# A change to a kernel

A Trainium2 kernel in raw Bass. Each change is traced through the code before it is run; then its result is given, and at the end why.

## The inputs

From the reference program:

~~~python
D_MODEL = 2048
BATCH = 1
SEQ = 512
DEPTH = 1
ATTN_HEAD_DIM = 128
ATTN_WIDTH = D_MODEL // 2
N_ATTN_HEADS = ATTN_WIDTH // ATTN_HEAD_DIM
POOL_WIDTH = D_MODEL // 4
POOL_WINDOWS = (2, 4, 8, 16)
POOL_GROUP = POOL_WIDTH // len(POOL_WINDOWS)
LRU_WIDTH = D_MODEL // 4
N_LRU_BLOCKS = 4
LRU_BLOCK = LRU_WIDTH // N_LRU_BLOCKS
LRU_C = 8.0
CONV_WIDTH = 4
N_IDX_HEADS = 16
IDX_DIM = 64
TOPK_MAX = 256
QUERY_BLOCK = 128
N_BUCKETS = 32
MAX_DISTANCE = 128
MLP_HIDDEN = 4 * D_MODEL
NORM_EPS = 1e-6
COLUMN_SIZES = (ATTN_WIDTH, ATTN_WIDTH, ATTN_WIDTH, N_IDX_HEADS * IDX_DIM, IDX_DIM,
                N_IDX_HEADS, POOL_WIDTH, LRU_WIDTH, LRU_WIDTH)
IN_WIDTH = 3 * ATTN_WIDTH + N_IDX_HEADS * IDX_DIM + IDX_DIM + N_IDX_HEADS + POOL_WIDTH + 2 * LRU_WIDTH
kernel_name = 'hybrid_dsa_pool_rglru_block'
~~~

The reference program's inputs, by name, type and shape:

~~~text
x: float32 [1, 512, 2048]
c: float32 [1, 2048]
positions: int32 [1, 512]
rel_bias: float32 [32, 8]
w_mod: float32 [1, 2048, 12288]
b_mod: float32 [1, 12288]
g_pre_mix: float32 [1, 2048]
g_post_mix: float32 [1, 2048]
g_pre_mlp: float32 [1, 2048]
g_post_mlp: float32 [1, 2048]
w_in: float32 [1, 2048, 5712]
pool_w: float32 [1, 4, 128, 128]
pool_scale: float32 [1, 512]
conv_w: float32 [1, 4, 512]
conv_b: float32 [1, 512]
gate_r_w: float32 [1, 4, 128, 128]
gate_r_b: float32 [1, 512]
gate_i_w: float32 [1, 4, 128, 128]
gate_i_b: float32 [1, 512]
lru_lambda: float32 [1, 512]
g_attn_out: float32 [1, 1024]
g_pool_out: float32 [1, 512]
g_lru_out: float32 [1, 512]
w_out: float32 [1, 2048, 2048]
w_mlp_up: float32 [1, 2048, 8192]
w_mlp_down: float32 [1, 8192, 2048]
~~~

## The kernel

This version passes the check below. Parts that the changes do not touch are left out, as marked.

~~~python
from contextlib import ExitStack
import numpy as np
import concourse.bass as bass
from concourse import mybir
F32 = mybir.dt.float32
F32R = mybir.dt.float32r
BF16 = mybir.dt.bfloat16
I32 = mybir.dt.int32
ALU = mybir.AluOpType
ACT = mybir.ActivationFunctionType
AXX = mybir.AxisListType.X
P = 128
D = 2048
T = 512
KD = D // P
TT = T // P
HEADS, HD = 8, 128
AW = HEADS * HD
IH, ID = 16, 64
GW = 512
CT = GW // P
TOPK = min(256, T // 4)
ROUNDS = TOPK // 8
HIDDEN = 4 * D
# ... lines 25 to 35 left out
RING = 4
STEP_SLOTS = 12
KS = 2
SG = KD // KS
G_KW, G_QI, G_LRU, G_GATE, G_POOL, G_K, G_Q, G_V = 0, 1, 3, 4, 5, 6, 8, 10
PROJ_GROUPS = 12
PROJ_SLABS = PROJ_GROUPS * SG
OUT_SLABS = TT * SG
MLP0 = PROJ_SLABS + OUT_SLABS
CHUNK = 1024
STEPS = HIDDEN // CHUNK
HT = CHUNK // P
UPG, DNG = CHUNK // 512, D // 512
DS = HT // KS
STEP_SLABS = UPG * SG + DNG * DS
SHIFT1, SCALE1, GATE1, SHIFT2, SCALE2, GATE2 = range(6)
# ... lines 52 to 76 stand in the diff
GROUP_OF = {"s0": 1, "s1": 1} | {f"g{g}": g for g in range(2, PROJ_GROUPS)} | {f"out{d}": PROJ_GROUPS + d for d in range(TT)}
CONV_DONE, U_ARG, SCANNED, GELU_ARG, LRU_DONE, POOL_DIFF, SQ_SUMMED = range(1, 8)
BRANCH_SQ = 10
KW = ID + IH
# ... lines 81 to 93 left out
def freed(who, n):
    return sum(who in by for _, by in STAGES[:n])
# ... lines 96 to 119 left out
def build(nc, x, x_turned, columns_in, positions, pos_columns, w_mod_first, w_mod, w_in, w_key,
# ... lines 121 to 124 left out
    w_mod_d, w_in_d, w_out_d = rows(w_mod), rows(w_in), rows(w_out)
# ... lines 126 to 130 left out
    with ExitStack() as ctx:
        def sb(name, shape, dt):
            return ctx.enter_context(nc.sbuf_tensor(name, shape, dt))
        def sem(name):
            return ctx.enter_context(nc.semaphore(name))
# ... lines 136 to 139 left out
        ones = sb("ones", [P, P], F32)
# ... lines 141 to 150 left out
        c_act = sb("c_act", [P, KD], F32)
        c_tmp = sb("c_tmp", [P, KD], F32)
        mod = sb("mod", [P, 6, KD], F32)
        mul = sb("mul", [P, 2, KD], F32)
# ... lines 155 to 165 left out
        def at(kb, name, shape, dt):
            with ExitStack() as e:
                if kb:
                    e.enter_context(nc.sbuf_tensor(f"below_{name}", [P, int(kb * 256)], F32))
                return e.enter_context(nc.sbuf_tensor(name, shape, dt))
# ... lines 171 to 185 left out
        acc_a = at(124, "acc_a", [P, D], F32)
        acc_b = at(12, "acc_b", [P, D], F32)
        mod_slabs = [at(kb, f"mod_slab{i}", [P, D], F32) for i, kb in enumerate((132, 140))]
# ... lines 189 to 233 left out
        x_in = [at(kb, f"x_in{t}", [P, D], F32) for t, kb in enumerate((20, 28, 4, 12))]
        y1 = at(36, "y1", [P, TT, D], F32)
        g1_bc = at(68, "g1_bc", [P, D], F32)
        slab_0 = at(4, "slab_0", [P, D], F32)
# ... lines 238 to 244 stand in the diff
        h2_lo = at(116, "h2_lo", [P, KD, T], F32R)
        y2 = at(20, "y2", [P, TT, D], F32)
        u2_hi = at(52, "u2_hi", [P, HT, T], F32R)
        u2_lo = at(68, "u2_lo", [P, HT, T], F32R)
# ... lines 249 to 254 stand in the diff
        def bank(stage, b):
            return psum[:, 4 * (stage % 2) + b, :]
        raw_landed = [sem(f"raw_landed{i}") for i in range(RING)]
        hi_ready, lo_pool, lo_dve, slab_used = sem("hi_ready"), sem("lo_pool"), sem("lo_dve"), sem("slab_used")
        stage_done, act_freed, dve_freed = sem("stage_done"), sem("act_freed"), sem("dve_freed")
        dve_chain, act_chain, pool_chain = sem("dve_chain"), sem("act_chain"), sem("pool_chain")
        ident_ready, cols_in, pos_in, x_landed = sem("ident_ready"), sem("cols_in"), sem("pos_in"), [sem(f"x_landed{t}") for t in range(TT)]
        mod_landed, mod_step = [sem(f"mod_landed{i}") for i in range(2)], sem("mod_step")
        ring_landed, ring_used = [sem(f"ring_landed{i}") for i in range(4)], sem("ring_used")
        rows_copied, cols_done = sem("rows_copied"), sem("cols_done")
        c_ready, start_done, xsq_ready, xsum_done, xn_ready, xrows_ready, xall_done = sem("c_ready"), sem("start_done"), sem("xsq_ready"), sem("xsum_done"), sem("xn_ready"), sem("xrows_ready"), sem("xall_done")
        bias_done, bias_copied, key_copied = sem("bias_done"), sem("bias_copied"), sem("key_copied")
        start_ready = sem("start_ready")
        consts, blk_ready, reach_ready = sem("consts"), sem("blk_ready"), sem("reach_ready")
        step_dve, step_pool, step_used = sem("step_dve"), sem("step_pool"), sem("step_used")
        bias_stored = [sem(f"bias_stored{i}") for i in range(2)]
        vec_ready, c_tanh, diag_ready = sem("vec_ready"), sem("c_tanh"), sem("diag_ready")
        root_ready, rinv_ready = sem("root_ready"), sem("rinv_ready")
        mul_ready, h_hi_ready, h_ready = sem("mul_ready"), sem("h_hi_ready"), sem("h_ready")
        turned, turned_used = sem("turned"), sem("turned_used")
        act_hi = sem("act_hi")
        idx_ready, widx_copied = sem("idx_ready"), sem("widx_copied")
        relu_ready, relu_used, score_done = sem("relu_ready"), sem("relu_used"), sem("score_done")
        gates_in, pool_in = sem("gates_in"), sem("pool_in")
        branch_act, branch_dve = sem("branch_act"), sem("branch_dve")
        out_squared, tile_done = sem("out_squared"), sem("tile_done")
        mask_done, gate_col, gate_stored, g_landed = sem("mask_done"), sem("gate_col"), sem("gate_stored"), sem("g_landed")
        bias_landed = [sem(f"bias_landed{i}") for i in range(BM_SLOTS)]
        bm_ready = sem("bm_ready")
        qk_hi, q_lo_ready, k_lo_ready = sem("qk_hi"), sem("q_lo_ready"), sem("k_lo_ready")
        s_done, max_ready, exp_ready, probs_ready, pt_done, pt_hi_ready, pt_lo_ready = (
            sem("s_done"), sem("max_ready"), sem("exp_ready"), sem("probs_ready"), sem("pt_done"),
            sem("pt_hi_ready"), sem("pt_lo_ready"))
        pv_done, o_ready, sq_ready, sq_used = sem("pv_done"), sem("o_ready"), sem("sq_ready"), sem("sq_used")
# ... lines 289 to 294 stand in the diff
            def __init__(self, eng, counter):
                self.eng, self.counter, self.n = eng, counter, 0
# ... lines 297 to 302 left out
            def link(self, instruction):
                self.put(instruction)
                self.wait()
# ... lines 306 to 319 left out
        def wait_lo(eng, s):
            if s < PROJ_SLABS:
                eng.wait_ge(lo_pool, s + 1)
            else:
                eng.wait_ge(lo_dve, s - PROJ_SLABS + 1)
        def wait_stage(eng, name):
            if name in GROUP_OF:
                eng.wait_ge(slab_used, SG * (GROUP_OF[name] + 1))
            else:
                counted = [k for k, _ in STAGES if k not in GROUP_OF]
                eng.wait_ge(stage_done, counted.index(name) + 1)
        def tile_finished(eng, t):
            if t < TT - 1:
                eng.wait_ge(tile_done, t + 1)
            else:
                wait_stage(eng, "out3")
        def cols(name):
            n, width = COLUMN[name]
            return col[:, n:n + width]
        def store_gate(eng, k):
            with nc.allow_non_contiguous_dma(reason="2048 elements"):
                eng.dma_start(gate_s[k:k + 1, :].rearrange("a (r p) -> p (a r)", p=P),
                              mod[:, (2, 5)[k], :]).then_inc(gate_stored, 16)
        block = ctx.enter_context(nc.Block())
        @block.sync
        def _(sp):
            def load_slab(s):
                if s >= RING:
                    wait_lo(sp, s - RING)
                src, n = slab_source(s)
                sp.dma_start(raw[:, s % RING, :, 0:n], src).then_inc(raw_landed[s % RING], 16)
            def load_mod(g):
                j, k = divmod(g, KD)
                dst, slot, _ = mod_slot(g)
                if g >= MOD_EARLY + 2:
                    sp.wait_ge(mod_step, g - MOD_EARLY - 1)
                else:
                    sp.wait_ge(ring_used, MOD_EARLY)
                m = MOD_ORDER[j] - 2
                sp.dma_start(dst, w_mod_d[:, k, D * m:D * (m + 1)]).then_inc(mod_landed[slot], 16)
# ... lines 360 to 367 left out
            for b in range(MOD_BLOCKS):
                for q in range(4):
                    load_ring(4 * b + q)
                load_slab(2 * b)
                load_slab(2 * b + 1)
            for s in range(2 * SG - 2, PROJ_SLABS):
                for g in mods_beside(s):
                    load_mod(g)
                load_slab(s + 2)
                if s == 2 * SG + 2:
# ... lines 378 to 386 stand in the diff
                        sp.dma_start(gates_w[:, k, :, :], w.rearrange("a g c d -> c (a g) d")).then_inc(gates_in, 16)
                if s == 44:
                    sp.wait_ge(gate_col, 1)
                    store_gate(sp, 0)
                if s == 50:
                    sp.dma_start(pool_ws[:], pool_w.rearrange("a g c d -> c (a g) d")).then_inc(pool_in, 16)
            load_slab(PROJ_SLABS + 2)
            load_slab(PROJ_SLABS + 3)
            wait_stage(sp, "g11")
            for it in range(HEADS * TT):
                if it >= BM_SLOTS:
                    sp.wait_ge(max_ready, it - BM_SLOTS + 1)
                sp.dma_start(bm[:, it % BM_SLOTS, :], bias_h[it // TT][:, it % TT, :]).then_inc(bias_landed[it % BM_SLOTS], 16)
            for s in range(PROJ_SLABS, MLP0):
                k = s - PROJ_SLABS
                if s + RING < MLP0:
                    load_slab(s + RING)
# ... lines 404 to 407 left out
                    sp.dma_start(g1_bc[:], gate_s[0:1, :].to_broadcast([P, D])).then_inc(g_landed, 16)
# ... lines 409 to 420 stand in the diff
                sp.wait_ge(lo_dve, i * STEP_SLABS + wait_count)
                if local < UPG * SG:
                    g, j = divmod(local, SG)
                    src = w_up_d[:, KS * j:KS * j + KS, bass.ds(i * CHUNK + 512 * g, 512)]
                else:
# ... lines 426 to 432 stand in the diff
                if local == RING - 1:
# ... lines 434 to 444 stand in the diff
                sp.wait_ge(x1_stored[t], 16)
            sp.wait_ge(slab_used, MLP0 + STEP_SLABS * (STEPS - 1) + UPG * SG)
            sp.dma_start(x1_in[:], x1_s).then_inc(x1_back, 16)
            for k in range(2 * TT):
                t, half = k // 2, slice(D // 2 * (k % 2), D // 2 * (k % 2) + D // 2)
                sp.wait_ge(final_ready, k + 1)
                sp.dma_start(out_d[:, t, half], x1_in[:, t, half]).then_inc(out_stored, 16)
# ... lines 452 to 455 left out
        def _(pool):
# ... lines 457 to 521 left out
            for it in range(HEADS * TT):
                b = bm[:, it % BM_SLOTS, :]
                pool.wait_ge(bias_landed[it % BM_SLOTS], 16 * (it // BM_SLOTS + 1))
                nc.gpsimd.tensor_tensor(b, b, mask[:, it % TT, :], ALU.add).then_inc(bm_ready, 1)
# ... lines 526 to 533 left out
                squares_of(hd)
            pool.wait_ge(turned, KD)
# ... lines 536 to 541 stand in the diff
                if n >= 2:
                    if freed("A", n - 1):
                        pe.wait_ge(act_freed, freed("A", n - 1))
                    if freed("D", n - 1):
                        pe.wait_ge(dve_freed, freed("D", n - 1))
            def three(o, a_hi, a_lo, b_hi, b_lo, first, last):
                nc.tensor.matmul(o, a_hi, b_hi, start=first, stop=False)
                nc.tensor.matmul(o, a_hi, b_lo, start=False, stop=False)
                return nc.tensor.matmul(o, a_lo, b_hi, start=False, stop=last)
            def weights(slot, j, cols):
                return w_hi[:, slot, j, cols], w_lo[:, slot, j, cols]
            def features_out(stage, slot, j, act, kt, first, last_, tiles=4):
                for b in range(tiles):
                    last = three(bank(stage, b), *weights(slot, j, slice(P * b, P * b + P)),
                                 act[0][:, kt, :], act[1][:, kt, :], first, last_)
                return last
# ... lines 558 to 563 left out
            def group(g, stage, emit, act, ready=None, tile=lambda n: n, **how):
                begin(stage)
                for j in range(SG):
                    s = g * SG + j
                    wait_lo(pe, s)
                    for k in range(KS):
# ... lines 570 to 572 left out
                        last = emit(stage, s % RING, k, act, tile(n), n == 0, n == KD - 1, **how)
                    last.then_inc(slab_used, 1)
            def mod_sum(j):
# ... lines 576 to 582 stand in the diff
                last.then_inc(stage_done, 1)
            def transposed(o, src, kt):
                for t in range(TT):
                    last = nc.tensor.matmul(o[:, P * t:P * t + P], src[:, t, P * kt:P * kt + P], diag[:, t, :],
# ... lines 587 to 621 left out
            def first_slabs(b):
                for s, stage, tiles in ((2 * b, STAGE["s0"], 1), (2 * b + 1, STAGE["s1"], 4)):
                    wait_lo(pe, s)
                    for k in range(KS):
                        kt = KS * b + k
                        pe.wait_ge(h_ready, kt + 1)
                        for t in range(tiles):
                            cols = slice(0, KW) if tiles == 1 else slice(P * t, P * t + P)
# ... lines 630 to 669 left out
            for m in range(TT * IH // 4):
                if m == 0:
                    pe.wait_ge(idx_ready, 1 + IH // 4)
                elif dots_of(4 * m)[1] == IH // 2:
                    pe.wait_ge(idx_ready, 1 + IH // 2)
# ... lines 675 to 687 left out
            for k, name in enumerate(("rgate", "igate")):
                n = STAGE[name]
                begin(n)
                for b in range(CT):
                    last = nc.tensor.matmul(bank(n, b), gates_w[:, k, b, :], xc[:, b, :], start=True, stop=True)
                last.then_inc(stage_done, 1)
            mod_sum(3)
# ... lines 695 to 701 stand in the diff
            begin(n)
            pe.wait_ge(pool_in, 16)
            pe.wait_ge(branch_dve, POOL_DIFF)
            for b in range(CT):
                last = nc.tensor.matmul(bank(n, b), pool_ws[:, b, :], (pool_b, pool_c)[b % 2][:, b, PAD:], start=True,
                                        stop=True)
            last.then_inc(stage_done, 1)
            group(G_V, STAGE["g10"], tokens_out, h)
# ... lines 710 to 716 left out
            pe.wait_ge(act_freed, freed("A", STAGE["ssq"] + 1))
# ... lines 718 to 727 left out
            def transpose_of(it):
                if it == 0:
                    pe.wait_ge(act_freed, freed("A", STAGE["g11"] + 1))
                    pe.wait_ge(dve_freed, freed("D", STAGE["g11"] + 1))
# ... lines 732 to 738 left out
            def values_of(pair):
                hd, half = divmod(pair, TT // 2)
# ... lines 741 to 743 left out
                cols = slice(HD * hd, HD * hd + HD)
# ... lines 745 to 749 left out
            def square_sum(hd):
                pe.wait_ge(sq_ready, hd + 1)
                nc.tensor.matmul(psum[:, SQ_BANK, :], ones[:], attn_sq[:], start=hd == 0, stop=hd == HEADS - 1).then_inc(sq_used, 1)
# ... lines 753 to 767 left out
            for d in range(TT):
                if d < TT - 1:
# ... lines 770 to 776 stand in the diff
                for tiles, slabs in [(range(TT), range(half))] + [(tiles, range(half, SG)) for tiles in TILE_ORDER]:
                    for j in slabs:
                        s = (PROJ_GROUPS + d) * SG + j
                        wait_lo(pe, s)
                        for k in range(KS * j, KS * j + KS):
                            last = tokens_out(n, s % RING, k % KS, (m_hi, m_lo), out_tile(k), k == 0, k == KD - 1, tiles)
                        if j == SG - 1 and tiles is not TILE_ORDER[-1]:
                            last.then_inc(tile_done, len(tiles))
                        elif j < half or tiles is TILE_ORDER[-1]:
                            last.then_inc(slab_used, 1)
            n0, a0, d0 = len(STAGES), freed("A", len(STAGES)), freed("D", len(STAGES))
            pe.wait_ge(act_freed, a0)
            pe.wait_ge(dve_freed, d0)
            def turn_x1(kt):
# ... lines 791 to 797 stand in the diff
                            pe.wait_ge(dve_freed, i * DNG + (d0 - UPG + 1 + u))
                        elif u < 2 * UPG:
                            pe.wait_ge(act_freed, i * UPG + (a0 + 1 + u - UPG))
                        else:
                            pe.wait_ge(dve_freed, i * DNG + (d0 + u - 2 * UPG + 1))
                    elif u == 0:
                        pe.wait_ge(diag_ready, TT)
                        for kt in range(4):
# ... lines 806 to 811 stand in the diff
                        local = first + j
                        pe.wait_ge(lo_dve, i * STEP_SLABS + (MLP0 - PROJ_SLABS + local + 1))
                        for k in range(KS):
                            kt = KS * j + k
# ... lines 816 to 822 stand in the diff
                                last = tokens_out(n0 + u, local % RING, k, (u2_hi, u2_lo), kt, kt == 0, kt == nk - 1)
                        last.then_inc(slab_used, 1)
                        if first_step and u == 0:
                            for kt in range(KS * j + 4, min(KS * j + 4 + KS, KD)):
                                turn_x1(kt)
            def last_stage(i):
                u = UPG + DNG - 1
                pe.wait_ge(dve_freed, i * DNG + (d0 + u - 2 * UPG + 1))
                for tiles in TILE_ORDER:
                    for kt in range(HT):
                        local = UPG * SG + DS * (DNG - 1) + kt // KS
                        if tiles is TILE_ORDER[0]:
                            pe.wait_ge(lo_dve, i * STEP_SLABS + (MLP0 - PROJ_SLABS + local + 1))
                        last = tokens_out(n0 + u, local % RING, kt % KS, (u2_hi, u2_lo), kt, kt == 0, kt == HT - 1, tiles)
                    last.then_inc(tile_done, len(tiles))
# ... lines 838 to 844 stand in the diff
            ch = Chain(act, act_chain)
            def split(s):
                act.wait_ge(raw_landed[s % RING], 16 * (s // RING + 1))
                if s >= RING:
                    act.wait_ge(slab_used, s - RING + 1)
                r, hi = raw[:, s % RING, :, :], w_hi[:, s % RING, :, :]
# ... lines 851 to 863 left out
            def h_high(sub, k, src, dst):
                nc.scalar.activation(dst[:, k, :], src, ACT.Identity, bias=mod[:, (1, 4)[sub], k:k + 1],
                                     scale=mul[:, sub, k:k + 1]).then_inc(h_hi_ready, 1)
# ... lines 867 to 869 left out
            nc.scalar.activation(c_tmp[:], cols("c"), ACT.Tanh, scale=0.5).then_inc(c_tanh, 1)
# ... lines 871 to 930 left out
            for m in range(TT * IH // 4):
                done(f"dots{m}")
                for b in range(4):
# ... lines 934 to 936 left out
                    nc.scalar.activation(relu[:, k % 2, :], bank(STAGE[f"dots{m}"], b), ACT.Relu).then_inc(relu_ready, 1)
# ... lines 938 to 978 left out
            act.wait_ge(mod_step, MOD_PROJ)
# ... lines 980 to 986 stand in the diff
            copy_out("g9", lambda b: q_t[:, 4 + b, :], scale=HD ** -0.5)
            act.wait_ge(mask_done, TT)
            done("poolmm")
            n = STAGE["poolmm"]
            for b in range(CT):
                ch.put(nc.scalar.activation(pool_o[:, b, :], bank(n, b), ACT.Copy, scale=cols("pool_scale")[:, b:b + 1]))
# ... lines 993 to 1001 left out
            for g in (10, 11):
# ... lines 1003 to 1009 left out
                for b in range(TT):
                    c0 = 512 * (g - 10)
                    nc.scalar.activation(v_hi[:, b, c0:c0 + 512], bank(STAGE[f"g{g}"], b), ACT.Copy).then_inc(act_hi, 1)
# ... lines 1013 to 1025 left out
            def pt_split(it):
                act.wait_ge(pt_done, it + 1)
                pair, half = divmod(it, 2)
# ... lines 1029 to 1064 left out
            n0 = len(STAGES)
            def split_mlp(i, local):
                act.wait_ge(raw_landed[local % RING], i * (16 * STEP_SLABS // RING) + 16 * ((MLP0 + local) // RING + 1))
                act.wait_ge(slab_used, i * STEP_SLABS + (MLP0 + local - RING + 1))
                nc.scalar.activation(w_hi[:, local % RING, :, :], raw[:, local % RING, :, :], ACT.Copy).then_inc(hi_ready, 1)
            def x1_squares(t):
                act.wait_ge(x1_ready, t + 1)
                ch.link(squares(y1[:, t, :], slab_1[:], stat[:, 0, 4 + t:5 + t]))
            for d in range(TT):
# ... lines 1074 to 1076 left out
                for t in range(TT):
# ... lines 1078 to 1082 left out
                    squares(bank(STAGE[f"out{d}"], t), sq_out[:], stat[:, 3 + d, t:t + 1]).then_inc(out_squared, 1)
# ... lines 1084 to 1103 left out
            def up_stage(i, u):
                act.wait_ge(slab_used, i * STEP_SLABS + (MLP0 + SG * (u + 1)))
                for b in range(4):
                    if not isinstance(i, int) or 4 * u + b >= 2:
                        act.wait_ge(up_used, i * HT + (4 * u + b - 1))
                    nc.scalar.activation(u_relu[:, b % 2, :], bank(n0 + u, b), ACT.Relu).then_inc(up_relu, 1)
                act.wait_ge(up_relu, i * HT + (4 * u + 4))
                act.sem_inc(act_freed, 1)
            def mlp_step(i, begin):
                for local in range(STEP_SLABS):
                    if local >= begin:
                        split_mlp(i, local)
                    if local in (SG + 2, 2 * SG + 2):
                        up_stage(i, (local - 2) // SG - 1)
# ... lines 1118 to 1131 left out
        def _(dve):
# ... lines 1133 to 1136 left out
            def free():
                ch.wait()
                dve.sem_inc(dve_freed, 1)
            def rsqrt(v_src, n, dst, scale, tmp, root=None):
                root = stat[:, 1, 0:n] if root is None else root
                v = stat[:, 7, 0:n]
                ch.link(V.tensor_scalar(v, v_src, scale, EPS, ALU.mult, ALU.add))
                ch.link(V.reciprocal(dst, root))
                ch.link(V.tensor_tensor(tmp, dst, dst, ALU.mult))
                ch.link(V.tensor_tensor(tmp, tmp, v, ALU.mult))
                ch.link(V.tensor_scalar(tmp, tmp, -0.5, 1.5, ALU.mult, ALU.add))
# ... lines 1148 to 1159 stand in the diff
                    V.tensor_scalar(acc[:], slab, c_act[:, k:k + 1], None, ALU.mult).then_inc(mod_step, 1)
                else:
                    dve.wait_ge(mod_step, g - MOD_EARLY)
                    V.scalar_tensor_tensor(acc[:], slab, c_act[:, k:k + 1], acc[:], ALU.mult, ALU.add).then_inc(mod_step, 1)
            dve.wait_ge(cols_in, 16)
            lam = cols("lam")
# ... lines 1166 to 1187 left out
            V.tensor_copy(c_pad[:, :, 0], c_act[:]).then_inc(c_ready, 1)
# ... lines 1189 to 1203 left out
            def mod_columns(b):
# ... lines 1205 to 1208 left out
                V.scalar_tensor_tensor(mul[:, 0, k], mod[:, 0, k], 1.0, cols("g_pre1")[:, k], ALU.add, ALU.mult).then_inc(mul_ready, 1)
                dve.wait_ge(mul_ready, b + 1)
            e_, z, z2, sp_ = lam_t[:, 1, :], lam_t[:, 3, :], lam_t[:, 4, :], lam_t[:, 5, :]
            def softplus():
# ... lines 1213 to 1217 left out
                ch.link(V.tensor_scalar(sp_, z2, 1.0 / 17, 1.0 / 15, ALU.mult, ALU.add))
                for odd in (13, 11, 9, 7, 5, 3, 1):
                    ch.link(V.tensor_tensor(sp_, sp_, z2, ALU.mult))
                    ch.link(V.tensor_scalar(sp_, sp_, 1.0 / odd, None, ALU.add))
                ch.link(V.tensor_tensor(sp_, sp_, z, ALU.mult))
                ch.link(V.scalar_tensor_tensor(sp_, sp_, 2.0, lam_t[:, 2, :], ALU.mult, ALU.add))
                ch.link(V.tensor_scalar(sp_, sp_, -LRU_C / 4, None, ALU.mult))
            def mod_out(j):
# ... lines 1226 to 1238 stand in the diff
                for b in banks:
                    ch.put(V.tensor_copy(dst[:, 4 * n + b, :], bank(STAGE[name], b)))
                free()
            def scaled_identity(first, end, at_):
                for t in range(first, end):
                    V.tensor_scalar(diag[:, t, :], ident[:], stat[:, 2, at_ + t:at_ + t + 1], None, ALU.mult).then_inc(diag_ready, 1)
            def h_low(sub, k, src, hi, lo):
                ch.link(V.tensor_scalar(h_full[:, k % 2, :], src, mul[:, sub, k:k + 1], mod[:, (1, 4)[sub], k:k + 1],
# ... lines 1247 to 1281 left out
            def beside_to(s, upto):
                while s < upto:
                    beside(s)
                    s += 1
                return s
            def low(dst, stage, b, hi, signal, n_hi):
                dve.wait_ge(act_hi, n_hi)
                V.tensor_tensor(dst, bank(stage, b), hi.bitcast(F32), ALU.subtract).then_inc(signal, 1)
# ... lines 1290 to 1296 left out
            V.tensor_tensor(ki_lo[0][0:ID, :], psum[0:ID, KI_BANK, :], ki_hi[0][0:ID, :].bitcast(F32),
                            ALU.subtract).then_inc(idx_ready, 1)
            dve.wait_ge(idx_ready, 1)
            dve.sem_inc(dve_freed, 1)
            for g in (1, 2):
                s = beside_to(s, SG * (g + 1) + (3 if g == 2 else 0))
                done("s1" if g == 1 else "g2")
                for b in range(4):
                    k = 4 * (g - 1) + b
                    low(qi_lo[:, k, :], STAGE["s1" if g == 1 else "g2"], b, qi_hi[:, k, :], idx_ready, 2 + k)
                dve.wait_ge(idx_ready, 1 + 4 * g)
                dve.sem_inc(dve_freed, 1)
            done("widx")
            for t in range(TT):
                ch.put(V.tensor_scalar(w_idx[:, t, :], bank(STAGE["widx"], 0)[:, IH * t:IH * t + IH], (IH * ID) ** -0.5, None,
                                       ALU.mult))
            free()
            for k in range(TT * IH):
                t, hd = dots_of(k)
                if k % (2 * IH) == 0:
# ... lines 1317 to 1319 left out
                dve.wait_ge(relu_ready, k + 1)
                if hd:
# ... lines 1322 to 1329 stand in the diff
            dve.wait_ge(branch_act, 1)
            taps = cols("conv_w")
            for b in range(CT):
                tap = [taps[:, CT * j + b:CT * j + b + 1] for j in range(4)]
                ch.link(V.tensor_scalar(xc[:, b, :], lru_in[:, b, :], tap[3], cols("conv_b")[:, b:b + 1], ALU.mult, ALU.add))
                for j in (2, 1, 0):
                    w = 3 - j
                    ch.link(V.scalar_tensor_tensor(xc[:, b, w:], lru_in[:, b, :T - w], tap[j], xc[:, b, w:], ALU.mult, ALU.add))
# ... lines 1338 to 1356 left out
            ch.link(V.tensor_scalar(i_t[:], i_t[:], 0.044715, 1.0, ALU.mult, ALU.add))
            ch.link(V.tensor_tensor(i_t[:], i_t[:], gate_in[:], ALU.mult))
            dve.sem_inc(branch_dve, 1)
            s = beside_to(s, SG * 6)
            dve.wait_ge(branch_act, 7)
            ch.link(V.scalar_tensor_tensor(gate_in[:], lru_in[:], 1.0, gate_in[:], ALU.add, ALU.mult))
# ... lines 1363 to 1369 stand in the diff
            dve.wait_ge(branch_act, 8)
            src, dst, w = pool_u, pool_b, 1
            for b in range(CT):
                ch.link(V.tensor_tensor(dst[:, b:, PAD:], src[:, b:, PAD:], src[:, b:, PAD - w:PAD - w + T], ALU.add))
                src, dst, w = dst, (pool_c if dst is pool_b else pool_b), 2 * w
            for b in range(CT):
                win = 2 ** (b + 1)
                o = (pool_b, pool_c)[b % 2]
                ch.link(V.tensor_tensor(pool_fix[:, b, 0:win], o[:, b, PAD:PAD + win], inv_n[:, 0:win], ALU.mult))
# ... lines 1379 to 1386 stand in the diff
                for sq in (pool_sq, lru_sq):
                    ch.put(V.tensor_tensor(sq[:, 0:n, :], sq[:, 0:n, :], sq[:, n:2 * n, :], ALU.add))
# ... lines 1389 to 1393 left out
            for g in (10, 11):
# ... lines 1395 to 1403 left out
                dve.sem_inc(dve_freed, 1)
# ... lines 1405 to 1417 left out
            def logits(it):
# ... lines 1419 to 1424 left out
                V.tensor_tensor_reduce(out=probs[:, j, :], in0=psum[:, S_BANK + it % 3, :], in1=bm[:, it % BM_SLOTS, :], scale=-1.0,
                                       scalar=3e38, op0=ALU.add, op1=ALU.min, accum_out=nmax[:, j:j + 1]).then_inc(max_ready, 1)
# ... lines 1427 to 1431 left out
            def pt_split(it):
                dve.wait_ge(pt_hi_ready, it + 1)
                pair, half = divmod(it, 2)
# ... lines 1435 to 1470 left out
            def split_mlp(i, local):
# ... lines 1472 to 1482 stand in the diff
                if d < TT - 1:
# ... lines 1484 to 1486 left out
                for t in range(TT):
# ... lines 1488 to 1491 left out
                    ch.put(V.tensor_tensor(y1[:, t, 512 * d:512 * d + 512], bank(STAGE[f"out{d}"], t),
                                           g1_bc[:, 512 * d:512 * d + 512], ALU.mult))
                    if d == TT - 1:
# ... lines 1495 to 1497 left out
                        V.scalar_tensor_tensor(y1[:, t, :], y1[:, t, :], stat[:, 2, t:t + 1], x_in[t][:], ALU.mult,
# ... lines 1499 to 1508 stand in the diff
            rsqrt(stat[:, 0, 4:4 + TT], TT, stat[:, 2, 4:4 + TT], 1.0 / D, stat[:, 2, 12:12 + TT], root=stat[:, 1, 4:4 + TT])
# ... lines 1510 to 1512 left out
            for k in range(KD):
                dve.wait_ge(h_hi_ready, KD + k + 1)
                h_low(1, k, psum[:, 4 * TURN_HALF + k % 4, :], h2_hi, h2_lo)
# ... lines 1516 to 1519 left out
            n0, d0 = len(STAGES), freed("D", len(STAGES))
# ... lines 1521 to 1532 left out
            def add_stage(i, d, last_step=False):
                dve.wait_ge(slab_used, i * STEP_SLABS + (MLP0 + UPG * SG + DS * (d + 1)))
                for t in range(TT):
# ... lines 1536 to 1542 left out
                    else:
                        last = V.tensor_tensor(y, y, bank(n0 + UPG + d, t), ALU.add)
                    if last_step:
                        last.then_inc(y2_done, 1)
                    elif t == TT - 1:
                        last.then_inc(dve_freed, 1)
                if last_step:
                    dve.wait_ge(y2_done, TT * d + TT)
                    dve.sem_inc(dve_freed, 1)
            def times_gate(d, t):
                c = slice(512 * d, 512 * d + 512)
                dve.wait_ge(y2_squared, TT * d + t + 1)
                ch.put(V.tensor_tensor(y2[:, t, c], y2[:, t, c], g2_bc[:, c], ALU.mult))
            def step(i, before, begin=0, last_step=False):
                for local in range(STEP_SLABS):
                    if local >= begin:
                        split_mlp(i, local)
# ... lines 1560 to 1565 stand in the diff
                    if r == 0 and 0 <= d < DNG - 1:
                        add_stage(i, d, last_step)
            step(0, None, EARLY_SPLITS)
            with dve.Fori(1, STEPS - 1) as i:
                step(i, i - 1)
            step(STEPS - 1, STEPS - 2, last_step=True)
            ch.n = c0 + HT * STEPS
# ... lines 1573 to 1578 left out
            for t in range(TT):
                dve.wait_ge(tile_done, TT - 1 + t + 1)
                y = y2[:, t, 512 * d:512 * d + 512]
                V.tensor_tensor(y, y, bank(n0 + UPG + d, t), ALU.add).then_inc(y2_done, 1)
# ... lines 1583 to 1588 left out
                for half in (slice(0, D // 2), slice(D // 2, D)):
                    V.scalar_tensor_tensor(x1_in[:, t, half], y2[:, t, half], stat[:, 2, t:t + 1], x1_in[:, t, half], ALU.mult,
                                           ALU.add).then_inc(final_ready, 1)
def kernel(**inputs):
# ... lines 1593 to 1611 left out
    first = np.stack([w_mod[:, D * m:D * (m + 1)] for m in MOD_ORDER[:2]], axis=1)
    first = first.reshape(KD, P, 2, MOD_BLOCKS, KS * P).transpose(3, 1, 0, 2, 4).reshape(MOD_BLOCKS, P, KD, 2 * KS * P)
# ... lines 1614 to 1632 left out
~~~

## The check

Each version is built for the chip and then run in the instruction-level simulator with its race detector on. The run must end, and the outputs must be finite and agree with the reference within bounds. A version can fail by a data race, a semaphore race, a deadlock, NaN or inf, wrong values, a read of memory that it has not written, or a refusal by the build. The simulator fills memory that was never written with NaN and refuses most reads of bytes that still belong to an earlier tile. The race detector takes semaphore waits and drains, with what follows from them, as order. Queue order serves between TensorE's matmuls and transposes, except in the row-tile case below; on another engine it does not order a compute instruction's write after an earlier compute instruction's read, whatever the distance. It also counts as data races, when nothing orders them, two engines on one PSUM bank and 32-partition quadrant, reads included; two matmuls from different row tiles of one tiling mode into one bank and quadrant; and two Pool instructions in which different Q7 cores both read or both write the same 16 partitions, the cores being counted from each operand's start partition. A wait on an engine's compute instruction covers its earlier compute instructions. Most reads of SBUF or PSUM bytes last written under another tensor's name are refused, padding included.

## Change 1, to the kernel above

~~~diff
--- before.py
+++ after.py
@@ -52,25 +52,26 @@
 MOD_ORDER = [SCALE1, SHIFT1, GATE1, SCALE2, SHIFT2, GATE2]
 MOD_EARLY = 2 * KD
 MOD_BLOCKS = KD // KS
-MOD_PROJ = 3 * KD
-MOD_DOTS = 3 * SG
-MOD_AGAIN = 3 * SG + 3
+MOD_PROJ = 2 * KD
+MOD_AGAIN = 3 * SG
+MOD_MORE = 2 * SG
 def mods_beside(s):
     if 2 * SG <= s < 3 * SG:
         i = s - 2 * SG
         first = MOD_EARLY + 3 * (i // 2) + 2 * (i % 2)
         return [first] if i % 2 else [first, first + 1]
-    if MOD_AGAIN <= s < MOD_AGAIN + 2 * KD:
-        return [MOD_EARLY + KD + s - MOD_AGAIN]
+    if MOD_AGAIN <= s < MOD_AGAIN + 2 * SG:
+        i = s - MOD_AGAIN
+        first = MOD_EARLY + 3 * SG // 2 + 5 * (i // 4) + i % 4 + (i % 4 > 0)
+        return [first] if i % 4 else [first, first + 1]
     return []
-DOTS_MOD = MOD_EARLY + 3 * SG // 2
 STAGES = (
     [("s0", "AD"), ("s1", "AD"), ("g2", "AD"), ("widx", "D")]
     + [(f"dots{n}", "A") for n in range(TT * IH // 4)]
     + [("g3", "A"), ("mod2", "D"), ("g4", "A"), ("rgate", "A"), ("igate", "A"), ("mod3", "D"), ("g5", "A"), ("g6", "A"),
-       ("g7", "A"), ("mod4", "D"), ("g8", "A"), ("g9", "A"), ("poolmm", "A"), ("g10", "AD"), ("ssq", "A"),
+       ("g7", "A"), ("g8", "A"), ("g9", "A"), ("poolmm", "A"), ("g10", "AD"), ("ssq", "A"),
        ("g11", "AD")]
-    + [("out0", "AD"), ("out1", "AD"), ("out2", "AD"), ("mod5", "D"), ("out3", "AD")]
+    + [("out0", "AD"), ("out1", "AD"), ("out2", "AD"), ("mod4", "D"), ("out3", "AD")]
 )
 STAGE = {name: n for n, (name, _) in enumerate(STAGES)}
 TURN_HALF = (len(STAGES) + 1) % 2
@@ -238,7 +239,7 @@
         slab_1 = at(76, "slab_1", [P, D], F32)
         def mod_slot(g):
             n = g - MOD_EARLY
-            mem = (slab_0, slab_1) if g >= 5 * KD else mod_slabs
+            mem = (slab_0, slab_1) if g >= 4 * KD else mod_slabs
             return mem[n % 2][:], n % 2, n // 2
         sq_out = at(148, "sq_out", [P, T], F32)
         h2_hi = at(84, "h2_hi", [P, KD, T], F32R)
@@ -249,6 +250,8 @@
         u_relu = at(0, "u_relu", [P, 2, T], F32)
         u_sq = at(4, "u_sq", [P, 2, T], F32)
         g2_bc = at(12, "g2_bc", [P, D], F32)
+        acc_g = at(12, "acc_g", [P, D], F32)
+        gate_slabs = [at(kb, f"gate_slab{i}", [P, D // 2], F32) for i, kb in enumerate((8, 148))]
         x1_in = at(84, "x1_in", [P, TT, D], F32)
         junk2 = at(116, "junk2", [P, D], F32)
         psum = ctx.enter_context(nc.psum_tensor("psum", [P, 8, 512], F32))
@@ -289,6 +292,7 @@
         mixed_full, mixed_hi, mixed_ready = sem("mixed_full"), sem("mixed_hi"), sem("mixed_ready")
         x_again, x1_ready, x1_stored = [sem(f"x_again{t}") for t in range(TT)], sem("x1_ready"), [sem(f"x1_stored{t}") for t in range(TT)]
         y2_zero, y2_done, y2_squared = sem("y2_zero"), sem("y2_done"), sem("y2_squared")
+        gate_landed, gate_step, gate_sum, gate_read = [sem(f"gate_landed{i}") for i in range(2)], sem("gate_step"), sem("gate_sum"), sem("gate_read")
         up_relu, up_used, u2_ready = sem("up_relu"), sem("up_used"), sem("u2_ready")
         x1_back, final_ready, out_stored = sem("x1_back"), sem("final_ready"), sem("out_stored")
         class Chain:
@@ -378,9 +382,6 @@
                     sp.wait_ge(idx_ready, 1)
                     sp.dma_start(ki_hi[1][ID:P, :].bitcast(F32), ki_hi[0][0:ID, :].bitcast(F32)).then_inc(key_copied, 16)
                     sp.dma_start(ki_lo[1][ID:P, :].bitcast(F32), ki_lo[0][0:ID, :].bitcast(F32)).then_inc(key_copied, 16)
-                if s == MOD_DOTS:
-                    for t in range(TT):
-                        load_mod(DOTS_MOD + t)
                 if s == MOD_AGAIN + 1:
                     sp.wait_ge(score_done, 1)
                     for k, w in enumerate((gate_r_w, gate_i_w)):
@@ -409,12 +410,12 @@
                 if k == SG:
                     sp.wait_ge(mixed_ready, KD)
                 if SG <= k < SG + KD:
-                    load_mod(5 * KD + k - SG)
+                    load_mod(4 * KD + k - SG)
                 if k in (2 * SG, 2 * SG + 4):
                     t = (k - 2 * SG) // 4
                     sp.dma_start(x_in[t][:], x_d[:, t, :]).then_inc(x_again[t], 16)
                 if k == SG + KD + 1:
-                    sp.wait_ge(mod_step, 6 * KD - MOD_EARLY)
+                    sp.wait_ge(mod_step, 5 * KD - MOD_EARLY)
                     sp.dma_start(x_in[2][:], x_d[:, 2, :]).then_inc(x_again[2], 16)
             def load_mlp(s, i, local):
                 wait_count = MLP0 - PROJ_SLABS - RING + 1 + local
@@ -426,7 +427,7 @@
                     g, j = divmod(local - UPG * SG, DS)
                     src = w_down_d[:, bass.ds(i * HT + KS * j, KS), 512 * g:512 * g + 512]
                 sp.dma_start(raw[:, s % RING, :, :], src).then_inc(raw_landed[s % RING], 16)
-            wait_stage(sp, "mod5")
+            wait_stage(sp, "mod4")
             sp.dma_start(x_in[3][:], x_d[:, 3, :]).then_inc(x_again[3], 16)
             for local in range(STEP_SLABS):
                 load_mlp(MLP0 + local, 0, local)
@@ -434,11 +435,11 @@
                     for t in range(TT):
                         sp.wait_ge(x1_ready, t + 1)
                         sp.dma_start(x1_s[:, t, :], y1[:, t, :]).then_inc(x1_stored[t], 16)
-                    sp.wait_ge(gate_col, 2)
-                    store_gate(sp, 1)
             with sp.Fori(1, STEPS) as i:
                 for local in range(STEP_SLABS):
                     load_mlp(MLP0 + local, i, local)
+            sp.wait_ge(gate_col, 2)
+            store_gate(sp, 1)
             sp.wait_ge(gate_stored, 32)
             sp.dma_start(g2_bc[:], gate_s[1:2, :].to_broadcast([P, D])).then_inc(g_landed, 16)
             for t in range(TT):
@@ -536,6 +537,28 @@
             for stored in x1_stored:
                 pool.wait_ge(stored, 16)
             nc.gpsimd.memset(y2[:, :, D - 512:D], 0.0).then_inc(y2_zero, 1)
+            def load_gate(q):
+                k, half = divmod(q, 2)
+                first = D * (MOD_ORDER[5] - 2) + D // 2 * half
+                if q >= 2:
+                    pool.wait_ge(gate_step, q - 1)
+                pool.dma_start(gate_slabs[q % 2][:], w_mod_d[:, k, first:first + D // 2]).then_inc(gate_landed[q % 2], 16)
+            for t in range(TT):
+                pool.wait_ge(x1_ready, t + 1)
+            load_gate(0)
+            load_gate(1)
+            for q in range(2 * KD):
+                k, half = divmod(q, 2)
+                acc = acc_g[:, D // 2 * half:D // 2 * half + D // 2]
+                pool.wait_ge(gate_landed[q % 2], 16 * (q // 2 + 1))
+                if k == 0:
+                    nc.gpsimd.tensor_scalar(acc, gate_slabs[q % 2][:], c_act[:, k:k + 1], None, ALU.mult).then_inc(gate_step, 1)
+                else:
+                    ch.link(nc.gpsimd.tensor_scalar(gate_slabs[q % 2][:], gate_slabs[q % 2][:], c_act[:, k:k + 1], None, ALU.mult))
+                    pool.wait_ge(gate_step, q - 1)
+                    nc.gpsimd.tensor_tensor(acc, acc, gate_slabs[q % 2][:], ALU.add).then_inc(gate_step, 1)
+                if q + 2 < 2 * KD:
+                    load_gate(q + 2)
         @block.tensor
         def _(pe):
             def begin(n):
@@ -576,7 +599,7 @@
                 n = STAGE[f"mod{j}"]
                 begin(n)
                 pe.wait_ge(mod_step, KD * (j + 1) - MOD_EARLY)
-                acc = acc_b if j % 2 else acc_a
+                acc = acc_a if j == 2 else acc_b
                 for k in range(KD):
                     last = nc.tensor.matmul(bank(n, 0)[:, k:k + 1], acc[:, P * k:P * k + P], ones[:, 0:1],
                                             start=True, stop=True)
@@ -695,7 +718,6 @@
             group(G_POOL, STAGE["g5"], features_out, h)
             group(G_K, STAGE["g6"], features_out, h)
             group(G_K + 1, STAGE["g7"], features_out, h)
-            mod_sum(4)
             group(G_Q, STAGE["g8"], features_out, h)
             group(G_Q + 1, STAGE["g9"], features_out, h)
             n = STAGE["poolmm"]
@@ -770,7 +792,7 @@
                     group(PROJ_GROUPS + d, STAGE[f"out{d}"], tokens_out, (m_hi, m_lo),
                           ready=mixed_ready if d == 0 else None, tile=out_tile)
                     continue
-                mod_sum(5)
+                mod_sum(4)
                 n = STAGE[f"out{d}"]
                 begin(n)
                 half = SG // 2
@@ -791,7 +813,7 @@
                 if kt >= 4:
                     pe.wait_ge(turned_used, kt - 3)
                 transposed(psum[:, 4 * TURN_HALF + kt % 4, :], y1, kt).then_inc(turned, 1)
-            def mlp_step(i, first_step, stages=UPG + DNG):
+            def mlp_step(i, first_step, stages=UPG + DNG, gate=False):
                 for u in range(stages):
                     if not first_step or u >= UPG:
                         if u < UPG:
@@ -806,6 +828,12 @@
                             turn_x1(kt)
                     else:
                         pe.wait_ge(turned_used, KD)
+                    if gate and u == 1:
+                        pe.wait_ge(gate_step, 2 * KD)
+                        for k in range(KD):
+                            last = nc.tensor.matmul(bank(n0 + u, CT - 1)[:, k:k + 1], acc_g[:, P * k:P * k + P], ones[:, 0:1],
+                                                    start=True, stop=True)
+                        last.then_inc(gate_sum, 1)
                     slabs, nk = (SG, KD) if u < UPG else (DS, HT)
                     first = SG * u if u < UPG else UPG * SG + DS * (u - UPG)
                     for j in range(slabs):
@@ -816,7 +844,11 @@
                             if u < UPG:
                                 if first_step and u == 0:
                                     pe.wait_ge(h_ready, KD + kt + 1)
-                                last = features_out(n0 + u, local % RING, k, (h2_hi, h2_lo), kt, kt == 0, kt == nk - 1)
+                                for b in range(CT):
+                                    if gate and u == 1 and kt == 0 and b == CT - 1:
+                                        pe.wait_ge(gate_read, 1)
+                                    last = three(bank(n0 + u, b), *weights(local % RING, k, slice(P * b, P * b + P)),
+                                                 h2_hi[:, kt, :], h2_lo[:, kt, :], kt == 0, kt == nk - 1)
                             else:
                                 if u == UPG:
                                     pe.wait_ge(u2_ready, i * HT + (kt + 1))
@@ -838,7 +870,7 @@
             mlp_step(0, True)
             with pe.Fori(1, STEPS - 1) as i:
                 mlp_step(i, False)
-            mlp_step(STEPS - 1, False, UPG + DNG - 1)
+            mlp_step(STEPS - 1, False, UPG + DNG - 1, gate=True)
             last_stage(STEPS - 1)
         @block.scalar
         def _(act):
@@ -980,7 +1012,7 @@
             copy_out("g6", lambda b: k_t[:, b, :])
             s = split_to(s, SG * 8 + 3)
             copy_out("g7", lambda b: k_t[:, 4 + b, :])
-            act.wait_ge(dve_freed, freed("D", STAGE["mod4"] + 1))
+            act.wait_ge(dve_freed, freed("D", STAGE["mod3"] + 1))
             s = split_to(s, SG * 9 + 3)
             copy_out("g8", lambda b: q_t[:, b, :], scale=HD ** -0.5)
             s = split_to(s, SG * 10 + 3)
@@ -1148,12 +1180,12 @@
                 ch.link(V.tensor_tensor(dst, dst, tmp, ALU.mult))
             def mod_add(g):
                 j, k = divmod(g, KD)
-                acc = acc_b if j % 2 else acc_a
+                acc = acc_a if j == 2 else acc_b
                 slab, slot, turn = mod_slot(g)
                 dve.wait_ge(mod_landed[slot], 16 * (turn + 1))
                 if k == 0:
-                    if j >= 4:
-                        wait_stage(dve, f"mod{j - 2}")
+                    if j == 4:
+                        wait_stage(dve, "mod3")
                     if j == 3:
                         for stored in bias_stored:
                             dve.wait_ge(stored, 16 * N_BIAS // 2)
@@ -1226,13 +1258,12 @@
                 done(f"mod{j}")
                 ch.link(V.tensor_tensor(mod[:, j, :], bank(STAGE[f"mod{j}"], 0)[:, 0:KD], cols(f"b_mod{j}"), ALU.add))
                 dve.sem_inc(dve_freed, 1)
-                if j in (2, 5):
-                    ch.link(V.tensor_tensor(mod[:, j, :], mod[:, j, :], cols("g_post1" if j == 2 else "g_post2"), ALU.mult))
+                if j == 2:
+                    ch.link(V.tensor_tensor(mod[:, 2, :], mod[:, 2, :], cols("g_post1"), ALU.mult))
                     dve.sem_inc(gate_col, 1)
-                if j in (0, 3):
-                    k = j // 3
-                    ch.link(V.scalar_tensor_tensor(mul[:, k, :], mod[:, j, :], 1.0, cols(f"g_pre{k + 1}"), ALU.add, ALU.mult))
-                if j in (1, 4):
+                if j == 3:
+                    ch.link(V.scalar_tensor_tensor(mul[:, 1, :], mod[:, 3, :], 1.0, cols("g_pre2"), ALU.add, ALU.mult))
+                if j == 4:
                     dve.sem_inc(mul_ready, 1)
             def evacuate(name, dst, n, banks):
                 done(name)
@@ -1322,8 +1353,6 @@
                     dve.wait_ge(relu_used, k - 1)
                 V.scalar_tensor_tensor(score[:, t, :], relu[:, k % 2, :], w_idx[:, t, hd:hd + 1], score[:, t, :], ALU.mult,
                                        ALU.add).then_inc(relu_used, 1)
-                if k % IH == IH - 1:
-                    mod_add(DOTS_MOD + k // IH)
             dve.wait_ge(relu_used, TT * IH)
             dve.sem_inc(score_done, 1)
             s = beside_to(s, SG * 4 + 3)
@@ -1363,7 +1392,7 @@
             wait_stage(dve, "mod3")
             ch.link(V.scalar_tensor_tensor(lru_o[:], r_t[:], 0.5, gate_in[:], ALU.mult, ALU.mult))
             dve.sem_inc(branch_dve, 1)
-            s = beside_to(s, MOD_AGAIN + 2 * KD)
+            s = beside_to(s, MOD_AGAIN + MOD_MORE)
             for t_ in (pool_u, pool_b, pool_c):
                 ch.put(V.memset(t_[:, :, 0:PAD], 0.0))
             ch.wait()
@@ -1379,8 +1408,6 @@
                 ch.link(V.scalar_tensor_tensor(o[:, b, PAD:], o[:, b, PAD:], 1.0 / win, pool_u[:, b, PAD:], ALU.mult, ALU.subtract))
                 ch.link(V.tensor_tensor(o[:, b, PAD:PAD + win], pool_fix[:, b, 0:win], pool_u[:, b, PAD:PAD + win], ALU.subtract))
             dve.sem_inc(branch_dve, 1)
-            s = beside_to(s, SG * 8 + 2)
-            mod_out(4)
             s = beside_to(s, TOPK_AT + TT * ROUNDS // 2)
             dve.wait_ge(branch_act, BRANCH_SQ)
             for n in (CT // 2, CT // 4):
@@ -1472,11 +1499,11 @@
                 dve.wait_ge(hi_ready, i * STEP_SLABS + (MLP0 + local + 1))
                 V.tensor_tensor(w_lo[:, local % RING, :, :], raw[:, local % RING, :, :],
                                 w_hi[:, local % RING, :, :].bitcast(F32), ALU.subtract).then_inc(lo_dve, 1)
-            g = 5 * KD
+            g = 4 * KD
             for d in range(TT):
                 while s < min(SG * (PROJ_GROUPS + d + 1) + 3, MLP0):
                     split(s)
-                    if s >= PROJ_SLABS + SG and g < 6 * KD:
+                    if s >= PROJ_SLABS + SG and g < 5 * KD:
                         mod_add(g)
                         g += 1
                     s += 1
@@ -1499,10 +1526,10 @@
                                                ALU.add).then_inc(x1_ready, 1)
                 free()
                 if d == 2:
-                    while g < 6 * KD:
+                    while g < 5 * KD:
                         mod_add(g)
                         g += 1
-                    mod_out(5)
+                    mod_out(4)
             for local in (0, 1):
                 split_mlp(0, local)
             dve.wait_ge(root_ready, 8)
@@ -1560,6 +1587,11 @@
                     if local == 2 and before is not None:
                         dve.wait_ge(y2_zero, 1)
                         add_stage(before, DNG - 1)
+                    if last_step and local == SG + 2:
+                        dve.wait_ge(gate_sum, 1)
+                        V.tensor_tensor(mod[:, 5, :], bank(n0 + 1, CT - 1)[:, 0:KD], cols("b_mod5"), ALU.add).then_inc(gate_read, 1)
+                        dve.wait_ge(gate_read, 1)
+                        V.tensor_tensor(mod[:, 5, :], mod[:, 5, :], cols("g_post2"), ALU.mult).then_inc(gate_col, 1)
                     if local in (SG + 2, 2 * SG + 2):
                         square_stage(i, (local - 2) // SG - 1)
                     d, r = divmod(local - UPG * SG - DS - 2, DS)
~~~

### Trace

1. The diff in order.
- Constants: `MOD_PROJ` 48→32, `MOD_AGAIN` 27→24, new `MOD_MORE` 16. `mods_beside` covers s 16..23 and 24..39. `MOD_DOTS` and `DOTS_MOD` go. In `STAGES` the old mod4 goes and mod5 is renamed mod4.
- `mod_slot`: slab_0/slab_1 from g = 64.
- Buffers: `acc_g` at 12 KiB, `gate_slabs` at 8 and 148 KiB. Semaphores: `gate_landed`, `gate_step`, `gate_sum`, `gate_read`.
- SP: dots loads removed, out-phase loads from 4*KD, waits renumbered, `store_gate(sp, 1)` after the Fori.
- Pool: 32 half-slab products summed into `acc_g`.
- PE: `mod_sum(4)` moved to before out3; in the last step 16 column matmuls into bank (n0+1, 3), with a wait on `gate_read`.
- ACT: a wait on mod3 in place of mod4.
- DVE: `mod_add`, `mod_out` and `beside_to` bounds changed; `mod_add(DOTS_MOD + k // IH)` removed; gate column formed in the last step.

2. Index coverage of `mods_beside`. With SG=8, KD=16, MOD_EARLY=32: s=16 gives 32,33; s=17 gives 34; s=23 (i=7) gives 32+9+2=43. For s=24 (i=0) first=32+12=44, giving 44,45; s=25 gives 44+1+1=46; s=26 gives 47; s=27 gives 48; s=28 gives 49,50; s=39 (i=15) gives 44+15+3+1=63. So 32..63 appear once each, and `g = 4 * KD` = 64 continues. The numbering has no hole.

3. Where are 44..47 loaded now? Before, SP issued them at s == 24 in one block. Now they are spread over SP iterations 24, 25 and 26. The SP body runs in program order: `for g in mods_beside(s): load_mod(g)`, `load_slab(s + 2)`, then the `if` tests. One test is `if s == MOD_AGAIN + 1: sp.wait_ge(score_done, 1)`. `MOD_AGAIN + 1` was 28 and is now 25. SP therefore issues 44, 45 (s=24), then 46 and slab 27 (s=25), and stops at `score_done >= 1`. `load_mod(47)` belongs to s=26, behind that wait.

4. Who raises `score_done`? DVE, with `dve.sem_inc(score_done, 1)` after `dve.wait_ge(relu_used, TT * IH)`, that is after the loop over 64 dots. Does DVE need mod 47 before that? In the loop over g in (1, 2), before the dots, it runs `s = beside_to(s, SG * (g + 1) + (3 if g == 2 else 0))`. For g=2 the bound is 27, so `beside(24)`, `beside(25)`, `beside(26)` run first. The body of `beside` is left out. The old `MOD_AGAIN` of 27 starts exactly at that bound, the old final bound `MOD_AGAIN + 2 * KD` ends exactly after the last entry, and the new `MOD_AGAIN + MOD_MORE` = 40 does the same for 39. These bounds fit a `beside(s)` that adds `mods_beside(s)` unshifted.

5. With that reading `beside(26)` calls `mod_add(47)`: n=15, slot 1, turn 7, `dve.wait_ge(mod_landed[1], 128)`. Slot 1 has loads for n=1,3,...,13 only, seven of them, value 112. The eighth is n=15, held behind `score_done`. DVE waits on SP's load and SP waits on DVE's increment. Other issuers? `load_mod` exists only in the sync block, and only it increments `mod_landed`. The semaphore cannot reach 128, so the cycle closes. In the old code nothing in s 24..26 named a mod, and the four dots loads came before the wait at s=28, so no cycle existed there.

6. Could a shift in the hidden `beside` avoid it? If entries were added three slabs later, 44 would be added only after the dots, SP would wait at `load_mod(46)` for `mod_step >= 13`, and it would resume. The printed bounds do not point to such a shift, but it is the one way out.

7. Out-phase mod4. Its accumulator is `acc_b` at 12..20 KiB; k=0 waits `wait_stage(dve, "mod3")`, the last reader. Loads g=64.. use n=32.., turn 16, in line with two slots of 16 loads each. x_in[3], also at 12 KiB, waits on stage mod4; x_in[2] waits for mod_step 48 = 5*16-32. These are consistent.

8. Pool gate sum. gate_slab0 covers 8..12 KiB, over x_in[2], whose last read precedes x1_ready; u_sq ends at 8. `acc_g` lies over x_in[3], read before x1_ready 4. gate_slab1 covers 148..152, over sq_out, whose squares feed x1 through the statistics. Pool waits for all four x1_ready. For q=2: load at q=0 waits gate_step 1, scale is linked, then `gate_step >= 1` covers the q=0 write of half 0. q=3 waits 2. q=31 waits 30, covering q=29. Load q=31 waits 30, so slot 1's add at q=29 is finished. Both halves are first written at k=0. Operands are all SBUF, legal for Pool. Other tensors above 150 KiB and the fixed total are left out, so no space sum can be formed.

9. Last-step gate. PE at u=1 has waited `dve_freed >= 4i + d0`, so the half of n0+1 is free. Its 16 start/stop columns are each complete, so clearing bits harms none. DVE reads bank 3 after gate_sum while PE writes banks 0..2; bank 3 at kt=0 waits gate_read. DVE has split locals 8, 9, 10 before its wait, and PE needs only 0..7 to reach gate_sum. No cycle forms. `acc_g` is overwritten by g2_bc only after gate_col 2, which follows gate_sum and so the PE reads.

10. Weighing. The late gate path orders its accesses. The early phase does not get that far: moving `MOD_AGAIN` to 24 also moves SP's `score_done` wait to s=25, ahead of load 47, while DVE's pre-dots `beside_to(..., 27)` requires 47. It depends on no schedule. The forecast is a hang before the dots, with the hidden body of `beside` as the remaining doubt.

Verdict before the run: it deadlocks (chance of passing: 12 in 100).

### Result

The version deadlocked.

~~~text
DeadlockException: Deadlock detected!
simulate(): machine quiescent with 45 timeline(s) still parked — deadlock:
  core 0 I-1122: parked on SemWait { wait: SyncWait { sync_type: semaphore, id: 104, ant_name: Some("hi_ready"), wait_mode: sem_ge_imm, wait_value: Some(28), wait_reg: None }, receive_overhead_ns: 35 }
  core 0 I-11260: parked on SemWait { wait: SyncWait { sync_type: semaphore, id: 122, ant_name: Some("mod_landed1"), wait_mode: sem_ge_imm, wait_value: Some(128), wait_reg: None }, receive_overhead_ns: 11 }
  core 0 I-203: parked on SemWait { wait: SyncWait { sync_type: semaphore, id: 165, ant_name: Some("score_done"), wait_mode: sem_ge_imm, wait_value: Some(1), wait_reg: None }, receive_overhead_ns: 0 }
[cut]
~~~

## Trying a fix

Step 5 found it: `mod_landed1` waits for 128 in `mod_add(47)`, `score_done` for 1 at `MOD_AGAIN + 1` = 25; `hi_ready` 28 is likely downstream. The list is cut. Load 47 must precede the `score_done` wait, so that test returns to slab 28.

~~~diff
--- before.py
+++ after.py
@@ -383,5 +383,5 @@
                     sp.dma_start(ki_hi[1][ID:P, :].bitcast(F32), ki_hi[0][0:ID, :].bitcast(F32)).then_inc(key_copied, 16)
                     sp.dma_start(ki_lo[1][ID:P, :].bitcast(F32), ki_lo[0][0:ID, :].bitcast(F32)).then_inc(key_copied, 16)
-                if s == MOD_AGAIN + 1:
+                if s == MOD_AGAIN + 4:
                     sp.wait_ge(score_done, 1)
                     for k, w in enumerate((gate_r_w, gate_i_w)):
~~~

SP now issues loads 44 to 48 before it can stop. Load 50 at slab 28 waits for `mod_step` 17, which DVE gives with 48 after the dots; slab 27 is already requested, and slab 28 cannot be split before group 3 runs. The gate weights keep their old place. The remaining risk is a second fault in the shortened mod schedule or the late gate path, since left-out buffers may have relied on old waits. Chance of passing: 80 in 100.

The patched version passed the check.

The pass confirms the cure and the late gate path; the patched version was not run on a chip. It adds no order and gives up only the gate-weight loads' earlier place. "Load 47 must precede" is too strong: DVE's bound of 27 could drop to 24. "loads 44 to 48" omits 49, whose `mod_step` 16 comes before the dots. That `hi_ready` 28 is downstream was a guess.

## Why change 1 failed

The rule comes from the code: a load that an engine needs before it ends the issuer's wait has to be issued ahead of that wait. Before the change, the four dots loads at s = 24 preceded the wait at s = 28, and none of the slabs 24 to 26 named a mod. A chip would hang too: unsatisfiable semaphore waits are one of the causes of hangs that the Trainium skill names under "Debugging Trainium Hangs".

The trace in hindsight. Steps 3 to 5 decided it and hold. Steps 4 to 6 rested on the left-out body of `beside`, read from its bounds as unshifted; the wait on `mod_landed1` settles that reading and closes step 6's doubt about a shift. Steps 7 to 9, on the out-phase sum and the late gate path, concern lines that the patch leaves as they are, and the patched version passed with them. The space total that step 8 left open is settled too, since both versions reached the simulator.

To carry over. When loads are moved to other trips of an issuing loop, list the waits in that loop between the old and new places, and check that the engine which ends each wait does not first need a load issued after it. A wait whose trip is tied to the changed constant moves as well.
